# A change to a kernel

A Trainium2 kernel in raw Bass. Each change is traced through the code before it is run; then its result is given, and at the end why.

## The inputs

From the reference program:

~~~python
D_MODEL = 1024
BATCH = 1
SEQ = 512
DEPTH = 2
N_MIXERS = 2
N_RET_LAYERS = (DEPTH + 1) // 2
N_DIFF_LAYERS = DEPTH // 2
RMS_EPS = 1e-6
RET_HEADS = 4
RET_DK = D_MODEL // RET_HEADS
RET_DV = 2 * RET_DK
RET_CHUNK = 128
ROPE_BASE = 10000.0
RET_IN = 2 * RET_HEADS * RET_DK + 2 * RET_HEADS * RET_DV
DIFF_HEADS = 8
DIFF_DH = D_MODEL // (2 * DIFF_HEADS)
DIFF_DV = 2 * DIFF_DH
DIFF_IN = 4 * DIFF_HEADS * DIFF_DH + DIFF_HEADS * DIFF_DV
Q_BLOCK = 128
NEG_BIG = -1e30
REL_BUCKETS = 32
REL_MAX_EXACT = REL_BUCKETS // 2
REL_MAX_DIST = 128
D_FF = -(-8 * D_MODEL // (3 * 256)) * 256
kernel_name = "hybrid_retention_diffattn_sandwich"
_drawn_inputs = setup_inputs
def setup_inputs(seed: int = 0) -> dict:
    key = jax.random.key(seed)
    ks = jax.random.split(key, 12)
    f32 = jnp.float32
    nrm = jax.random.normal
    return {
        "x": nrm(ks[0], (BATCH, SEQ, D_MODEL), f32),
        "norm_gains": 1.0 + 0.05 * nrm(ks[1], (DEPTH, 4, D_MODEL), f32),
        "ret_w_in": nrm(ks[2], (N_RET_LAYERS, D_MODEL, RET_IN), f32) * D_MODEL ** -0.5,
        "ret_w_out": nrm(ks[3], (N_RET_LAYERS, RET_HEADS * RET_DV, D_MODEL), f32)
                     * (RET_HEADS * RET_DV) ** -0.5,
        "diff_w_in": nrm(ks[4], (N_DIFF_LAYERS, D_MODEL, DIFF_IN), f32) * D_MODEL ** -0.5,
        "diff_w_out": nrm(ks[5], (N_DIFF_LAYERS, DIFF_HEADS * DIFF_DV, D_MODEL), f32)
                      * (DIFF_HEADS * DIFF_DV) ** -0.5,
        "diff_lambda": 0.1 * nrm(ks[6], (N_DIFF_LAYERS, 4, DIFF_DH), f32),
        "diff_subln": 1.0 + 0.05 * nrm(ks[7], (N_DIFF_LAYERS, DIFF_DV), f32),
        "rel_bias_table": 0.5 * nrm(ks[8], (REL_BUCKETS, DIFF_HEADS), f32),
        "ffn_w_gate": nrm(ks[9], (DEPTH, D_MODEL, D_FF), f32) * D_MODEL ** -0.5,
        "ffn_w_up": nrm(ks[10], (DEPTH, D_MODEL, D_FF), f32) * D_MODEL ** -0.5,
        "ffn_w_down": nrm(ks[11], (DEPTH, D_FF, D_MODEL), f32) * D_FF ** -0.5,
    }
def setup_inputs(seed=0):
    import zlib
    import numpy as np
    out = dict(_drawn_inputs(seed))
    spreads = {}
    factors = {}
    for name, (base, spread) in spreads.items():
        noise = np.random.default_rng([zlib.crc32(name.encode()), seed]).standard_normal(out[name].shape)
        drawn = base * np.exp(spread * noise) if base else spread * noise
        out[name] = __import__('jax').numpy.asarray(drawn.astype(out[name].dtype))
    for name, factor in factors.items():
        out[name] = (out[name] * factor).astype(out[name].dtype)
    return out
~~~

## The kernel

This version passes the check below. Parts that the changes do not touch are left out, as marked.

~~~python
from contextlib import ExitStack
import concourse.bass as bass
import numpy as np
from concourse import mybir
F32 = mybir.dt.float32
F32R = mybir.dt.float32r
BF16 = mybir.dt.bfloat16
ACT = mybir.ActivationFunctionType
ALU = mybir.AluOpType
AX_X = mybir.AxisListType.X
P = 128
S = 512
D = 1024
ST = S // P
KT = D // P
EPS = 1e-6
BANK = 512
RET_HEADS = 4
RET_DK = D // RET_HEADS
RET_DV = 2 * RET_DK
DIFF_HEADS = 8
DIFF_DH = D // (2 * DIFF_HEADS)
DIFF_DV = 2 * DIFF_DH
GROUP = 2
GROUPS = DIFF_HEADS // GROUP
LAMBDA_INIT = 0.8 - 0.6 * float(np.exp(-0.3))
BUCKETS = 32
MASKED = 1e30
D_FF = -(-8 * D // (3 * 256)) * 256
FT = D_FF // P
UNIT = 2048
HALF = UNIT // 2
PACKED = S + 384 + P + 256
RET_OFF = {3: 0, 2: 512, 0: 896, 1: 1024}
OFF = {1: 0, 3: 256, 2: 768, 0: 1152}
RET_N = 6
RETO_U = RET_N * RET_HEADS
RETO_N = RET_HEADS * RET_DV // (2 * P)
FFN_N = FT // 2
GU_U = [RETO_U + RETO_N, 0]
DN_U = [GU_U[0] + 2 * FFN_N, 0]
DIFF_U = DN_U[0] + FFN_N
DIFF_N = 4
DIFFO_U = DIFF_U + DIFF_N * GROUPS
DIFFO_N = KT // 2
GU_U[1] = DIFFO_U + DIFFO_N
DN_U[1] = GU_U[1] + 2 * FFN_N
CLOSERS = [(RETO_U, RETO_N), (DN_U[0], FFN_N), (DIFFO_U, DIFFO_N), (DN_U[1], FFN_N)]
CLOSER_BASE = [sum(n for _, n in CLOSERS[:c]) for c in range(4)]
PRIME = 2
def build(nc, A, out):
    bias_rows = nc.dram_tensor("bias_rows", (DIFF_HEADS, 640), F32, kind="Internal").ap()
    bias_tiles = nc.dram_tensor("bias_tiles", (DIFF_HEADS, P, S), F32, kind="Internal").ap()
    with ExitStack() as ctx:
        def sb(name, shape, dt=F32, within=ctx):
            return within.enter_context(nc.sbuf_tensor(name, shape, dt))
        def sem(name):
            return ctx.enter_context(nc.semaphore(name))
# ... lines 59 to 93 left out
            spare_lo = sb("spare_lo", [P, UNIT], F32R, ffn)
            act_hi = [sb(f"act_hi{i}", [P, 2, S], F32R, ffn) for i in range(3)]
            act_lo = [sb(f"act_lo{i}", [P, 2, S], F32R, ffn) for i in range(3)]
        with ExitStack() as diff:
            oT = sb("oT", [P, KT, S], within=diff)
            q_hi = sb("q_hi", [P, GROUP, S], F32R, diff)
            q_lo = sb("q_lo", [P, GROUP, S], F32R, diff)
            k_hi = sb("k_hi", [P, GROUP, S], F32R, diff)
            k_lo = sb("k_lo", [P, GROUP, S], F32R, diff)
            v_hi = sb("v_hi", [P, ST, GROUP * DIFF_DV], F32R, diff)
            v_lo = sb("v_lo", [P, ST, GROUP * DIFF_DV], F32R, diff)
            o_n = [sb(f"o_n{j}", [P, ST, P], within=diff) for j in range(GROUP)]
            nbias = [sb(f"nbias{j}", [P, S], within=diff) for j in range(GROUP)]
            sb("under_spare", [P, 2 * UNIT], within=diff)
            aT_hi = sb("aT_hi", [P, PACKED], F32R, diff)
            aT_lo = sb("aT_lo", [P, PACKED], F32R, diff)
            lg0 = sb("lg0", [P, 2, PACKED], within=diff)
        lg = [lg0[:], tmp[:].rearrange("p a d -> p (a d)")[:, 0:2 * PACKED].rearrange("p (i n) -> p i n", i=2)]
        ps = ctx.enter_context(nc.psum_tensor("ps", [P, 8 * BANK], F32))
        def bank(b, n=1):
            return ps[:, b * BANK:(b + n) * BANK]
        def scores(t, i):
            at = 4 * BANK + 256 * i if t == 1 else 2 * BANK * i + OFF[t] - 256
            return ps[:, at:at + (t + 1) * P]
        turned_maps = ps[:, 4 * BANK + 256:7 * BANK]
        o_bank = (1, 3)
        oT_bank = ((5, 6), (6, 7))
        q_bank, k_bank, v_bank = (7, 0), (2, 7), (5, 6)
        raw_in = [sem(f"raw_in{i}") for i in range(2)]
        w_hi_made = sem("w_hi_made")
        w_split = sem("w_split")
        w_used = sem("w_used")
        w_pool = sem("w_pool")
        a_hi_made = sem("a_hi_made")
        a_split = sem("a_split")
        x_in = [sem(f"x_in{t}") for t in range(ST)]
        const_in = sem("const_in")
# ... lines 131 to 183 left out
        q_split = sem("q_split")
        k_hi_made = sem("k_hi_made")
        k_split = sem("k_split")
        v_hi_made = sem("v_hi_made")
        v_split = sem("v_split")
# ... lines 189 to 192 left out
        exp_made = sem("exp_made")
        recip_made = sem("recip_made")
        lam_scaled = sem("lam_scaled")
        e1_scaled = sem("e1_scaled")
        attn_made = sem("attn_made")
        a_turned = sem("a_turned")
        aT_hi_made = sem("aT_hi_made")
        aT_split = sem("aT_split")
        o_mm = sem("o_mm")
        o_sq = sem("o_sq")
        o_ssq = sem("o_ssq")
        o_ms = sem("o_ms")
        o_rstd = sem("o_rstd")
        o_normed = sem("o_normed")
        o_turned = sem("o_turned")
        oT_made = sem("oT_made")
        sil_made = sem("sil_made")
        hid_made = sem("hid_made")
        ret_in_w = A["ret_w_in"][0].rearrange("(k p) n -> p k n", p=P)
        diff_in_w = A["diff_w_in"][0].rearrange("(k p) n -> p k n", p=P)
        gate_w = [A["ffn_w_gate"][l].rearrange("(k p) n -> p k n", p=P) for l in range(2)]
        up_w = [A["ffn_w_up"][l].rearrange("(k p) n -> p k n", p=P) for l in range(2)]
        close_w = [w.rearrange("(k p) n -> p k n", p=P) for w in (
            A["ret_w_out"][0], A["ffn_w_down"][0], A["diff_w_out"][0], A["ffn_w_down"][1])]
        def turned_rows(c, t):
            b = 2 * (t % 2) if c == 0 else 2 * t
            return bank(b, 2).rearrange("p (k s) -> p k s", k=KT)
        def v_rows(t):
            return bank(v_bank[t // 2])[:, 256 * (t % 2):256 * (t % 2) + 256]
        def two_rows(half):
            return bank(v_bank[half]).rearrange("p (t n) -> p t n", t=2)
        def spread(src, n):
            return bass.AP(tensor=src.tensor, offset=src.offset, ap=[[0, P], [1, n]])
        def weight_parts(slot):
            return (w_hi[slot][:], w_lo[slot][:]) if slot < 2 else (spare_hi[:], spare_lo[:])
        def last_slots(c):
            a, b = (CLOSERS[c][0] + CLOSERS[c][1] - 1) % 2, (CLOSERS[c][0] + CLOSERS[c][1]) % 2
            return (b, 2, a, b) if c == 1 else (2, b, a, 2)
        def closing_steps(c, step, eng):
            n = CLOSERS[c][1]
            pairs = (n - 4) // 2
            step(0, 0)
            if pairs:
                with eng.Fori(0, pairs) as i:
                    for j in (1, 2):
                        step(2 * i + j, j)
            for i in range(1 + 2 * pairs, n - 3):
                step(i, i)
# ... lines 241 to 243 left out
            def load(u, slot, src, free=True):
                if free:
                    sp.wait_ge(w_split, u - 1 + PRIME)
                k, n = src.shape[1], src.shape[2]
                dst = raw[slot][:, 0:k * n].rearrange("p (k n) -> p k n", k=k)
                sp.dma_start(dst, src).then_inc(raw_in[slot], 16)
            def decay_of(h):
                sp.dma_start(decay[:], A["decay"][:, bass.ds(h * PACKED, PACKED)]).then_inc(decay_in, 16)
            def ret_columns(first, h, n, j=None):
                tiles = slice(0, KT) if j is None else slice(4 * j, 4 * j + 4)
                return ret_in_w[:, tiles, bass.ds(h * n + first, n)]
            def ret_units(h):
                u = 1 + RET_N * h
                load(u, 1, ret_columns(0, h, RET_DK))
                load(u + 1, 0, ret_columns(D, h, RET_DK))
                load(u + 2, 1, ret_columns(2 * D, h, RET_DV, 1))
                load(u + 3, 0, ret_columns(4 * D, h, RET_DV, 0))
                load(u + 4, 1, ret_columns(4 * D, h, RET_DV, 1))
# ... lines 262 to 277 left out
            def closing(c):
                u0, n = CLOSERS[c]
                def step(i, par):
                    load(u0 + i, (u0 + par) % 2, close_w[c][:, bass.ds(2 * i, 2), :])
                load(u0, u0 % 2, close_w[c][:, 0:2, :])
                gain = A["norm_gains"][c // 2]
                sp.wait_ge(pre_scaled, ST * (c + 1))
                if c:
                    sp.wait_ge(post_scaled, ST * c)
                else:
                    sp.wait_ge(qk_split, 2 * RET_HEADS)
                sp.dma_start(g_post[:], spread(gain[2 * (c % 2) + 1], D)).then_inc(gpost_in, 16)
                if c < 3:
                    nxt = A["norm_gains"][(c + 1) // 2][2 * ((c + 1) % 2)]
                    sp.dma_start(g_pre[:], spread(nxt, D)).then_inc(gpre_in, 16)
                def but_first(i, par):
                    if not (isinstance(i, int) and i == 0):
                        step(i, par)
                closing_steps(c, but_first, sp)
                for i in range(n - 3, n):
                    step(i, i)
            def gate_up(l):
                with sp.Fori(0, FFN_N) as i:
                    u = GU_U[l] + 2 * i
                    load(u, GU_U[l] % 2, gate_w[l][:, :, bass.ds(i * 256, 256)])
                    load(u + 1, (GU_U[l] + 1) % 2, up_w[l][:, :, bass.ds(i * 256, 256)])
            s0, s1 = DIFF_U % 2, (DIFF_U + 1) % 2
            def load_qk(u, g):
                load(u, s0, diff_in_w[:, :, bass.ds(g * 256, 256)])
                load(u + 1, s1, diff_in_w[:, :, bass.ds(g * 256 + D, 256)])
            def load_v(u, g):
                for j in range(2):
                    load(u + j, (s0, s1)[j], diff_in_w[:, 4 * j:4 * j + 4, bass.ds(g * 256 + 2 * D, 256)])
            def bias_tile(head, j):
                src = bias_tiles[bass.ds(head, 1)].rearrange("a p s -> (a p) s")
                sp.dma_start(nbias[j][:], src).then_inc(nbias_in[j], 16)
# ... lines 314 to 337 left out
        def _(pool):
# ... lines 339 to 341 left out
            def rsqrt(mean_sq, ms_sem, ms_n, out_ap, done, cols):
                nc.gpsimd.tensor_tensor(out_ap, mean_sq, eps[:, 0:cols], ALU.add).then_inc(ms_sem, 1)
                pool.wait_ge(ms_sem, ms_n)
                nc.gpsimd.tensor_tensor(out_ap, out_ap, expo[:, 0:cols], ALU.pow).then_inc(done, 1)
            def pre(c, t):
                pool.wait_ge(pre_ssq, ST * c + t + 1)
                rsqrt(ssq[:, 4 + t:5 + t], pre_ms, ST * c + t + 1, rstd[:, 4 + t:5 + t], pre_rstd, 1)
            def post(c, t):
                pool.wait_ge(post_ssq, ST * c + t + 1)
                rsqrt(ssq[:, t:t + 1], post_ms, ST * c + t + 1, rstd[:, t:t + 1], post_rstd, 1)
# ... lines 352 to 376 left out
            def scale_second(head, j):
                pool.wait_ge(lam_scaled, head + 1)
                for t in range(ST):
                    e1 = lg[j][:, 1, OFF[t]:OFF[t] + (t + 1) * P]
                    nc.gpsimd.tensor_tensor(e1, e1, stat[j][:, 20 + t:21 + t].to_broadcast([P, (t + 1) * P]),
                                            ALU.mult).then_inc(e1_scaled, 1)
            def o_norm(head, j):
                pool.wait_ge(o_ssq, head + 1)
                rsqrt(stat[j][:, 24:28], o_ms, head + 1, stat[j][:, 28:32], o_rstd, ST)
# ... lines 386 to 393 left out
        def _(act):
# ... lines 395 to 399 left out
            def prep(u, slot, high=None, used=None, size=UNIT):
                act.wait_ge(w_used, (u - 1 if used is None else used) + PRIME)
                act.wait_ge(raw_in[slot], 8 * (u - slot) + 16)
                high = w_hi[slot][:] if high is None else high
                nc.scalar.activation(high, raw[slot][:, 0:size], ACT.Copy).then_inc(w_hi_made, 1)
            def mean_square(src, col, done, before):
                for s, count in before:
                    if isinstance(count, int) and count == 0:
                        continue
                    act.wait_ge(s, count)
                n = src.shape[-1]
                nc.scalar.activation(junk[:, 0:n], src, ACT.Square, scale=n ** -0.5, accum_out=ssq[:, col:col + 1]).then_inc(done, 1)
            def pre_square(c, t):
                if c == 0:
                    act.wait_ge(x_in[t], 16)
                else:
                    act.wait_ge(x_added, ST * (c - 1) + t + 1)
                before = [(pre_ssq, ST * c + t)]
                if c:
                    before.append((post_ssq, ST * (c - 1) + (2, 2, 3, 4)[t]))
                mean_square(x[:, t, :], 4 + t, pre_ssq, before)
            def pre_high(c, t):
                act.wait_ge(pre_turned, ST * c + t + 1)
                nc.scalar.activation(h_hi[:, :, t * P:(t + 1) * P],
                                     turned_rows(c, t), ACT.Copy).then_inc(h_hi_made, 1)
            def post_square(c, t):
                if t < ST - 1:
                    act.wait_ge(row_done, (ST - 1) * c + t + 1)
                else:
                    act.wait_ge(w_used, CLOSERS[c][0] + CLOSERS[c][1] + PRIME)
                before = [(post_ssq, ST * c + t)]
                if c < 3:
                    before.append((pre_ssq, ST * (c + 1) + (0, 0, 2, 3)[t]))
                mean_square(bank(2 * t, 2), t, post_ssq, before)
# ... lines 434 to 454 left out
            def a_high(c, i, slot):
                src = (yT, hidden, oT, hidden)[c]
                nc.scalar.activation(act_hi[slot][:], src[:, bass.ds(2 * i, 2), :], ACT.Copy).then_inc(a_hi_made, 1)
            def closing(c):
                u0, n = CLOSERS[c]
                def step(i, par):
                    prep(u0 + i + 1, (u0 + par + 1) % 2)
                    a_high(c, i + 1, (u0 + par + 1) % 2)
                closing_steps(c, step, act)
                slots = last_slots(c)
                a_high(c, n - 2, 2)
                prep(u0 + n - 2, (u0 + n) % 2, weight_parts(slots[0])[0], used=u0 + n - 4 if slots[0] == 2 else None)
                prep(u0 + n - 1, (u0 + n - 1) % 2, weight_parts(slots[1])[0], used=u0 + n - 3)
                a_high(c, n - 1, (u0 + n) % 2)
                boundary(c)
            def gate_up(l):
                def step(i, first=False, last=False):
                    u = GU_U[l] + 2 * i
                    if first:
# ... lines 474 to 504 left out
            act.dma_start(bias_tiles, diagonals).then_inc(bias_spread, 16)
            def ret_head(h, last=False):
                u = 1 + RET_N * h
                for j in range(2):
                    prep(u + 1 + j, j)
                    act.wait_ge(rot_made, 2 * h + 1 + j)
                    nc.scalar.activation(qk_hi[:, 2 * j:2 * j + 2, :], tmp[:, 0, :].rearrange("p (a s) -> p a s", a=2),
                                         ACT.Copy).then_inc(qk_hi_made, 1)
                prep(u + 3, 0)
                for t in range(ST):
                    if t < ST - 1:
                        act.wait_ge(rv_row, (ST - 1) * h + t + 1)
                    else:
                        act.wait_ge(w_used, u + 3 + PRIME)
                    nc.scalar.activation(rv_hi[:, t, :], bank(4 + t), ACT.Copy).then_inc(rv_hi_made, 1)
                prep(u + 4, 1)
                act.wait_ge(inner_made, h + 1)
                nc.scalar.activation(in_hi[:], tmp[:].rearrange("p a d -> p (a d)")[:, 0:PACKED],
                                     ACT.Copy).then_inc(inner_hi_made, 1)
                prep(u + 5, 0)
                for t in range(ST):
# ... lines 526 to 529 left out
                for t in range(ST):
                    if t < ST - 1:
                        act.wait_ge(gate_row, (ST - 1) * h + t + 1)
                    else:
                        act.wait_ge(w_used, u + 5 + PRIME)
                    nc.scalar.activation(gated[:, t, :], bank(4 + t), ACT.Silu).then_inc(gate_made, 1)
                if not last:
                    prep(u + 6, 1)
                for t in range(ST):
                    act.wait_ge(y_turned, ST * h + t + 1)
                    nc.scalar.activation(yT[:, bass.ds(4 * h, 4), t * P:(t + 1) * P],
                                         bank(t).rearrange("p (a s) -> p a s", a=4), ACT.Copy).then_inc(yT_made, 1)
            with act.Fori(0, RET_HEADS - 1) as h:
                ret_head(h)
            ret_head(RET_HEADS - 1, last=True)
            closing(0)
            gate_up(0)
            closing(1)
            def q_high(j, b):
                nc.scalar.activation(q_hi[:, j, :], bank(b), ACT.Copy, scale=-(DIFF_DH ** -0.5)).then_inc(q_hi_made, 1)
            def k_high(j, b):
                nc.scalar.activation(k_hi[:, j, :], bank(b), ACT.Copy).then_inc(k_hi_made, 1)
            def v_high(half):
                nc.scalar.activation(v_hi[:, 2 * half:2 * half + 2, :], two_rows(half), ACT.Copy).then_inc(v_hi_made, 1)
            def exps(head, j):
                for n, (t, i) in enumerate(ORDER):
                    act.wait_ge(lg_made, 8 * head + n + 1)
                    e = lg[j][:, i, OFF[t]:OFF[t] + (t + 1) * P]
                    nc.scalar.activation(e, e, ACT.Exp, bias=stat[j][:, 4 * i + t:4 * i + t + 1], scale=-1.0,
                                         accum_out=stat[j][:, 8 + 4 * i + t:9 + 4 * i + t]).then_inc(exp_made, 1)
            def aT_high(head):
                act.wait_ge(a_turned, head + 1)
                nc.scalar.activation(aT_hi[:], turned_maps, ACT.Copy).then_inc(aT_hi_made, 1)
            def o_square(head, j):
                act.wait_ge(o_mm, head + 1)
                nc.scalar.activation(o_n[j][:], bank(o_bank[j]).rearrange("p (a d) -> p a d", a=ST),
                                     ACT.Square, scale=DIFF_DV ** -0.5).then_inc(o_sq, 1)
            def oT_copy(head, j, b):
                act.wait_ge(o_turned, head + 1)
                nc.scalar.activation(oT[:, bass.ds(head, 1), :].rearrange("p a s -> p (a s)"), bank(b), ACT.Copy,
                                     scale=subg[:, 1:2]).then_inc(oT_made, 1)
            s0, s1 = DIFF_U % 2, (DIFF_U + 1) % 2
            def prep_v(u, used):
                prep(u, s0, spare_hi[:, 0:HALF], used, HALF)
                prep(u + 1, s1, spare_hi[:, HALF:UNIT], used, HALF)
            act.wait_ge(w_used, DIFF_U + 1 + PRIME)
# ... lines 576 to 626 left out
        def _(dve):
            nc.vector.memset(rel[BUCKETS:BUCKETS + 1, :], MASKED).then_inc(set_up, 1)
            dve.sem_inc(w_split, PRIME)
            dve.sem_inc(w_used, PRIME)
            dve.sem_inc(hid_made, 1)
            dve.sem_inc(yT_made, ST)
            dve.sem_inc(oT_made, 1)
            def low(out_ap, whole, high, done):
                nc.vector.tensor_tensor(out_ap, whole, high.bitcast(F32), ALU.subtract).then_inc(done, 1)
            def prep(u, slot, place=None):
                high, rest = weight_parts(slot if place is None else place)
                dve.wait_ge(w_hi_made, u + 1)
                low(rest, raw[slot][:], high, w_split)
            def pre_scale(c, t):
                dve.wait_ge(pre_rstd, ST * c + t + 1)
                if t == 0:
                    dve.wait_ge(gpre_in, 16 * (c + 1))
                if c == 0 and t >= 1:
                    dve.wait_ge(pre_turned, t)
                if c and t == 1:
                    dve.wait_ge(x_added, ST * (c - 1) + 1)
                if c and t == 2:
                    dve.wait_ge(pre_turned, ST * c + 1)
                nc.vector.scalar_tensor_tensor(out=tmp[:, pre_place(c, t), :], in0=x[:, t, :], scalar=rstd[:, 4 + t:5 + t],
                                               in1=g_pre[:], op0=ALU.mult, op1=ALU.mult).then_inc(pre_scaled, 1)
            def pre_low(c, t):
                dve.wait_ge(h_hi_made, ST * c + t + 1)
                low(h_lo[:, :, t * P:(t + 1) * P], turned_rows(c, t),
                    h_hi[:, :, t * P:(t + 1) * P], h_split)
            def post_scale(c, t):
                dve.wait_ge(post_rstd, ST * c + t + 1)
                if t == 0:
                    dve.wait_ge(gpost_in, 16 * (c + 1))
                if t >= 2:
                    dve.wait_ge(x_added, ST * c + t)
                if t == 3 and c < 3:
                    dve.wait_ge(pre_turned, ST * (c + 1) + 2)
                nc.vector.scalar_tensor_tensor(out=tmp[:, POST_PLACE[t], :], in0=bank(2 * t, 2),
                                               scalar=rstd[:, t:t + 1], in1=g_post[:],
                                               op0=ALU.mult, op1=ALU.mult).then_inc(post_scaled, 1)
            def post_add(c, t):
                dve.wait_ge(post_scaled, ST * c + t + 1)
                dve.wait_ge(x_added, ST * c + t)
                nc.vector.tensor_tensor(x[:, t, :], x[:, t, :], tmp[:, POST_PLACE[t], :], ALU.add).then_inc(x_added, 1)
            def boundary(c):
                for t in range(2 if c < 3 else ST):
# ... lines 673 to 695 left out
            def a_low(c, i, slot):
                src = (yT, hidden, oT, hidden)[c]
                dve.wait_ge(a_hi_made, CLOSER_BASE[c] + i + 1)
                low(act_lo[slot][:], src[:, bass.ds(2 * i, 2), :], act_hi[slot][:], a_split)
            def closing(c):
                u0, n = CLOSERS[c]
                def step(i, par):
                    prep(u0 + i + 1, (u0 + par + 1) % 2)
                    a_low(c, i + 1, (u0 + par + 1) % 2)
                closing_steps(c, step, dve)
                slots = last_slots(c)
                a_low(c, n - 2, 2)
                prep(u0 + n - 2, (u0 + n) % 2, slots[0])
                prep(u0 + n - 1, (u0 + n - 1) % 2, slots[1])
                a_low(c, n - 1, (u0 + n) % 2)
                boundary(c)
            def gate_up(l):
                def step(i, first=False, last=False):
                    u = GU_U[l] + 2 * i
                    if not first:
                        prep(u + 1, (GU_U[l] + 1) % 2)
                    prep(u + 2, GU_U[l] % 2)
                    if last:
                        a_low(2 * l + 1, 0, (u + 2) % 2)
                    dve.wait_ge(sil_made, FFN_N * l + i + 1)
                    dve.wait_ge(w_used, u + 2 + PRIME)
                    nc.vector.tensor_tensor(hidden[:, bass.ds(2 * i, 2), :], sil[:],
                                            bank(2, 2).rearrange("p (a s) -> p a s", a=2), ALU.mult)\
                        .then_inc(hid_made, 1)
# ... lines 725 to 736 left out
            dve.wait_ge(bias_mm, 1)
            nc.vector.tensor_copy(tmp[0:DIFF_HEADS, 1, 0:640], ps[0:DIFF_HEADS, 6 * BANK:6 * BANK + 640]).then_inc(bias_cp, 1)
            pre_low(0, 3)
            prep(1, 1)
            dve.wait_ge(lam_in, 32)
            lt = tmp[:, 1, 640:640 + 4 * DIFF_DH]
            for i in range(2):
                a, b = lt[:, 128 * i:128 * i + 64], lt[:, 128 * i + 64:128 * i + 128]
                nc.vector.tensor_tensor_reduce(out=junk[:, 64 * i:64 * i + 64],
                                               in0=a, in1=b, scale=1.0, scalar=0.0,
                                               op0=ALU.mult, op1=ALU.add, accum_out=lam[:, i:i + 1]).then_inc(lam_sum, 1)
            dve.wait_ge(lam_exp, 1)
            nc.vector.tensor_tensor(lam[:, 4:5], lam[:, 3:4], lam[:, 2:3], ALU.subtract).then_inc(lam_made, 1)
            nc.vector.tensor_scalar(subg[:, 1:2], subg[:, 0:1], 1.0 - LAMBDA_INIT, None, ALU.mult).then_inc(lam_made, 1)
            dve.wait_ge(lam_made, 2)
            nc.vector.tensor_scalar(lam[:, 5:6], lam[:, 4:5], -LAMBDA_INIT, None, ALU.add).then_inc(lam_made, 1)
            dve.wait_ge(bias_stored, 16)
            dve.wait_ge(cs_in, 16)
            def ret_head(h, last=False):
                u = 1 + RET_N * h
                ac = tmp[:, 0, :].rearrange("p (a s) -> p a s", a=2)
                bd = tmp[:, 1, :].rearrange("p (a s) -> p a s", a=2)
                for j in range(2):
# ... lines 760 to 766 left out
                    nc.vector.tensor_tensor(ac[:, 1, :], x1, cs[:, 1, :], ALU.mult)
                    nc.vector.tensor_tensor(bd[:, 1, :], x2, cs[:, 0, :], ALU.mult).then_inc(rot_mul, 1)
                    dve.wait_ge(rot_mul, 2 * h + 1 + j)
                    nc.vector.tensor_tensor(ac[:, 0, :], ac[:, 0, :], bd[:, 0, :], ALU.subtract)
                    nc.vector.tensor_tensor(ac[:, 1, :], ac[:, 1, :], bd[:, 1, :], ALU.add).then_inc(rot_made, 1)
                    dve.wait_ge(qk_hi_made, 2 * h + 1 + j)
                    low(qk_lo[:, 2 * j:2 * j + 2, :], ac, qk_hi[:, 2 * j:2 * j + 2, :], qk_split)
# ... lines 774 to 780 left out
                inner = tmp[:].rearrange("p a d -> p (a d)")[:, 0:PACKED]
                nc.vector.tensor_tensor(inner, ps[:, 0:PACKED], decay[:], ALU.mult).then_inc(inner_made, 1)
                dve.wait_ge(inner_hi_made, h + 1)
                low(in_lo[:], inner, in_hi[:], inner_split)
# ... lines 785 to 800 left out
            def q_low(head, j, b):
                dve.wait_ge(q_hi_made, head + 1)
                nc.vector.scalar_tensor_tensor(out=q_lo[:, j, :], in0=bank(b), scalar=-(DIFF_DH ** -0.5),
                                               in1=q_hi[:, j, :].bitcast(F32), op0=ALU.mult,
                                               op1=ALU.subtract).then_inc(q_split, 1)
            def k_low(head, j, b):
                dve.wait_ge(k_hi_made, head + 1)
                low(k_lo[:, j, :], bank(b), k_hi[:, j, :], k_split)
            def v_low(g, half):
                dve.wait_ge(v_hi_made, 2 * g + half + 1)
                at = slice(2 * half, 2 * half + 2)
                low(v_lo[:, at, :], two_rows(half), v_hi[:, at, :], v_split)
            def logits(head, j):
                dve.wait_ge(qk_mm, head + 1)
                dve.wait_ge(nbias_in[j], 8 * (head - j) + 16)
                nc.vector.memset(stat[j][:, 32:33], 0.0).then_inc(inputs_seen, 1)
                dve.wait_ge(lam_made, 3)
                for n, (t, i) in enumerate(ORDER):
                    w = (t + 1) * P
                    nc.vector.tensor_tensor_reduce(out=lg[j][:, i, OFF[t]:OFF[t] + w], in0=scores(t, i),
                                                   in1=nbias[j][:, S - w:S], scale=1.0, scalar=3e38,
                                                   op0=ALU.add, op1=ALU.min,
                                                   accum_out=stat[j][:, 4 * i + t:4 * i + t + 1]).then_inc(lg_made, 1)
            def over_sums(head, j):
                st = stat[j]
                dve.wait_ge(inputs_seen, head + 1)
                dve.wait_ge(exp_made, 8 * head + 8)
                nc.vector.reciprocal(st[:, 16:24], st[:, 8:16]).then_inc(recip_made, 1)
                dve.wait_ge(recip_made, head + 1)
                nc.vector.tensor_scalar(st[:, 20:24], st[:, 20:24], lam[:, 5:6], None, ALU.mult).then_inc(lam_scaled, 1)
            def attn(head, j):
                for t in range(ST):
                    dve.wait_ge(e1_scaled, ST * head + t + 1)
                    w = (t + 1) * P
                    e0, e1 = (lg[j][:, i, OFF[t]:OFF[t] + w] for i in range(2))
                    nc.vector.scalar_tensor_tensor(out=e0, in0=e0, scalar=stat[j][:, 16 + t:17 + t], in1=e1,
                                                   op0=ALU.mult, op1=ALU.add).then_inc(attn_made, 1)
            def aT_low(head):
                dve.wait_ge(aT_hi_made, head + 1)
                low(aT_lo[:], turned_maps, aT_hi[:], aT_split)
            def o_norm(head, j):
                st = stat[j]
                dve.wait_ge(o_sq, head + 1)
                nc.vector.tensor_reduce(st[:, 24:28], o_n[j][:], AX_X, ALU.add).then_inc(o_ssq, 1)
                dve.wait_ge(o_rstd, head + 1)
                nc.vector.tensor_tensor(o_n[j][:], bank(o_bank[j]).rearrange("p (a d) -> p a d", a=ST),
                                        st[:, 28:32].unsqueeze(2).to_broadcast([P, ST, P]), ALU.mult)\
                    .then_inc(o_normed, 1)
            s0, s1 = DIFF_U % 2, (DIFF_U + 1) % 2
            def prep_v(u):
                for j, at in enumerate((slice(0, HALF), slice(HALF, UNIT))):
                    dve.wait_ge(w_hi_made, u + j + 1)
                    low(spare_lo[:, at], raw[(s0, s1)[j]][:, 0:HALF], spare_hi[:, at], w_split)
            for j in range(GROUP):
                q_low(j, j, j)
# ... lines 856 to 858 left out
            with dve.Fori(0, GROUPS - 1) as g:
# ... lines 860 to 865 left out
                v_low(g, 0)
                attn(head, 0)
                v_low(g, 1)
                logits(head + 1, 1)
                q_low(head + 2, 0, q_bank[0])
                over_sums(head + 1, 1)
                aT_low(head)
                attn(head + 1, 1)
                q_low(head + 3, 1, q_bank[1])
                aT_low(head + 1)
                o_norm(head, 0)
                prep_v(u + 4)
                k_low(head + 2, 0, k_bank[0])
                o_norm(head + 1, 1)
                k_low(head + 3, 1, k_bank[1])
            g, head = GROUPS - 1, DIFF_HEADS - GROUP
            logits(head, 0)
            prep(DIFFO_U, s0)
            over_sums(head, 0)
            v_low(g, 0)
            attn(head, 0)
            logits(head + 1, 1)
            v_low(g, 1)
            aT_low(head)
            over_sums(head + 1, 1)
            attn(head + 1, 1)
            o_norm(head, 0)
            aT_low(head + 1)
            a_low(2, 0, DIFFO_U % 2)
            o_norm(head + 1, 1)
            closing(2)
            gate_up(1)
            closing(3)
        @block.tensor
        def _(pe):
            def three(out_ap, a_hi, a_lo, b_hi, b_lo, start, stop):
                nc.tensor.matmul(out_ap, a_hi, b_hi, start=start, stop=False)
                nc.tensor.matmul(out_ap, a_hi, b_lo, start=False, stop=False)
                return nc.tensor.matmul(out_ap, a_lo, b_hi, start=False, stop=stop)
            def column_tile(w, m, out_bank, cols=slice(0, S)):
                wh, wl = (x.rearrange("p (k n) -> p k n", k=KT)[:, :, m * P:(m + 1) * P] for x in w)
                for k in range(KT):
                    mm = three(bank(out_bank)[:, cols], wh[:, k, :], wl[:, k, :], h_hi[:, k, cols], h_lo[:, k, cols],
                               k == 0, k == KT - 1)
                return mm
            def columns(u, slot, banks):
                pe.wait_ge(w_split, u + 1 + PRIME)
                for m in range(2):
                    mm = column_tile(weight_parts(slot), m, banks[m])
                mm.then_inc(w_used, 1)
            def row_tile(w, t, tiles, out_ap, n, first):
                wh, wl = (x.rearrange("p (k n) -> p k n", k=tiles) for x in w)
                at = slice(t * P, (t + 1) * P)
                for k in range(tiles):
                    kk = first + k
                    mm = three(out_ap, h_hi[:, kk, at], h_lo[:, kk, at], wh[:, k, :], wl[:, k, :], kk == 0, kk == KT - 1)
                return mm
            def ret_rows(u, slot, half, before=None, row_sem=None):
                pe.wait_ge(w_split, u + 1 + PRIME)
                for t in range(ST):
                    if before:
                        before(t)
                    mm = row_tile(weight_parts(slot), t, 4, bank(4 + t), RET_DV, 4 * half)
                    if row_sem is not None and t < ST - 1:
                        mm.then_inc(row_sem, 1)
                mm.then_inc(w_used, 1)
            def turn_rows(c, t):
                pe.wait_ge(pre_scaled, ST * c + t + 1)
                if c == 0 and t >= 2:
                    pe.wait_ge(h_split, t - 1)
                rows = turned_rows(c, t)
                for k in range(KT):
                    mm = nc.tensor.transpose(rows[:, k, :], tmp[:, pre_place(c, t), k * P:(k + 1) * P], ident[:])
                mm.then_inc(pre_turned, 1)
            def closing(c, order, between=None):
                u0, n = CLOSERS[c]
                def row(i, slot, act_slot, t, start=False, stop=False):
                    wh, wl = (w.rearrange("p (k n) -> p k n", k=2) for w in weight_parts(slot))
                    at = slice(t * P, (t + 1) * P)
                    for k in range(2):
                        for half in range(2):
                            cols = slice(half * BANK, (half + 1) * BANK)
                            mm = three(bank(2 * t + half), act_hi[act_slot][:, k, at], act_lo[act_slot][:, k, at],
                                       wh[:, k, cols], wl[:, k, cols], start and k == 0, stop and k == 1)
                    return mm
                def ready(i):
                    pe.wait_ge(w_split, u0 + i + 1 + PRIME)
                    pe.wait_ge(a_split, CLOSER_BASE[c] + i + 1)
                def step(i, par):
                    ready(i)
                    first = isinstance(i, int) and i == 0
                    slot = (u0 + par) % 2
                    for m, t in enumerate(order if first else range(ST)):
                        if first and between:
                            between(m)
                        mm = row(i, slot, slot, t, first)
                    mm.then_inc(w_used, 1)
                closing_steps(c, step, pe)
                slots = last_slots(c)
                places = ((slots[2], slots[2]), (slots[0], 2), (slots[1], (u0 + n) % 2))
                for m, t in LAST_ROWS:
                    if t == 0:
                        ready(n - 3 + m)
                    if c < 3 and (m, t) == (2, 2):
                        turn_rows(c + 1, 0)
                    if c < 3 and (m, t) == (1, 3):
                        turn_rows(c + 1, 1)
                    mm = row(n - 3 + m, *places[m], t, stop=m == 2)
                    if t == ST - 1:
                        mm.then_inc(w_used, 1)
                    elif m == 2:
                        mm.then_inc(row_done, 1)
            def after_closing(c):
                u = CLOSERS[c][0] + CLOSERS[c][1]
                for half in range(2):
                    cols = slice(half * 256, half * 256 + 256)
                    pe.wait_ge(h_split, ST * (c + 1) + 2 * half + 2)
                    for j in range(2):
                        pe.wait_ge(w_split, u + j + 1 + PRIME)
# ... lines 985 to 991 left out
            def gate_up(l):
                after_closing(2 * l)
                pe.wait_ge(sil_made, FFN_N * l + 1)
                with pe.Fori(1, FFN_N) as i:
                    u = GU_U[l] + 2 * i
                    columns(u, GU_U[l] % 2, (0, 1))
                    pe.wait_ge(hid_made, 1 + FFN_N * l + i)
                    columns(u + 1, (GU_U[l] + 1) % 2, (2, 3))
                    pe.wait_ge(sil_made, FFN_N * l + i + 1)
# ... lines 1001 to 1009 left out
            def first_rows(t):
                pe.wait_ge(h_split, t + 1)
                if t == 2:
                    pe.wait_ge(bias_cp, 1)
# ... lines 1014 to 1020 left out
            def turn_y(h):
                for t in range(ST):
                    pe.wait_ge(y_made, ST * h + t + 1)
                    for a in range(4):
                        mm = nc.tensor.transpose(bank(t)[:, a * P:(a + 1) * P], gated[:, t, a * P:(a + 1) * P], ident[:])
                    mm.then_inc(y_turned, 1)
            def ret_head(h, last=False):
                u = 1 + RET_N * h
                pe.wait_ge(yT_made, ST * h + ST)
# ... lines 1030 to 1051 left out
                    def before(t):
                        pe.wait_ge(gate_made, ST * h + t + 1)
                        if t == ST - 1:
                            turn_y(h)
# ... lines 1056 to 1060 left out
            def between_ret(m):
                if m < 2:
                    pe.wait_ge(gate_made, ST * h + 2 * m + 2)
                if m == 1:
                    turn_y(h)
                if m >= 2:
                    pe.wait_ge(yT_made, ST * RET_HEADS + 2 * (m - 1))
            def between_ffn(l):
                def between(m):
                    if m == 2:
                        pe.wait_ge(hid_made, 1 + FFN_N * (l + 1))
                return between
# ... lines 1073 to 1075 left out
            def attention_scores(head, j):
                pe.wait_ge(q_split, head + 1)
                pe.wait_ge(k_split, head + 1)
                for n, pair in enumerate(PAIRS):
# ... lines 1080 to 1090 left out
            def turn_maps(head, j):
                for t in range(ST):
                    pe.wait_ge(attn_made, ST * head + t + 1)
                    for k in range(t + 1):
                        at = slice(OFF[t] + k * P, OFF[t] + (k + 1) * P)
                        mm = nc.tensor.transpose(turned_maps[:, at], lg[j][:, 0, at], ident[:])
                mm.then_inc(a_turned, 1)
            def attention_out(head, j):
                pe.wait_ge(aT_split, head + 1)
                for t in range(ST):
                    o = bank(o_bank[j])[:, t * P:(t + 1) * P]
                    for k in range(t + 1):
                        at = slice(OFF[t] + k * P, OFF[t] + (k + 1) * P)
                        dv = slice(j * DIFF_DV, (j + 1) * DIFF_DV)
                        mm = three(o, aT_hi[:, at], aT_lo[:, at], v_hi[:, k, dv], v_lo[:, k, dv], k == 0, k == t)
                mm.then_inc(o_mm, 1)
            def turn_o(head, j, b):
                pe.wait_ge(o_normed, head + 1)
                for t in range(ST):
                    mm = nc.tensor.transpose(bank(b)[:, t * P:(t + 1) * P], o_n[j][:, t, :], ident[:])
                mm.then_inc(o_turned, 1)
            def v_tiles(half):
                for t in (2 * half, 2 * half + 1):
                    mm = row_tile(weight_parts(2), t, KT, v_rows(t), 256, 0)
                return mm
            s0, s1 = DIFF_U % 2, (DIFF_U + 1) % 2
            after_closing(1)
            pe.wait_ge(k_split, GROUP)
            with pe.Fori(0, GROUPS - 1) as g:
                u = DIFF_U + 2 + DIFF_N * g
# ... lines 1121 to 1128 left out
                pe.wait_ge(w_split, u + 3 + PRIME)
                column_tile(weight_parts(s0), 0, q_bank[0]).then_inc(q_tile, 1)
                pe.wait_ge(v_split, 2 * g + 2)
                pe.wait_ge(lg_made, 8 * head + 16)
                turn_maps(head, 0)
                column_tile(weight_parts(s0), 1, q_bank[1]).then_inc(w_used, 1)
                attention_out(head, 0)
                turn_maps(head + 1, 1)
                pe.wait_ge(w_split, u + 4 + PRIME)
                column_tile(weight_parts(s1), 0, k_bank[0]).then_inc(k_tile, 1)
                attention_out(head + 1, 1)
                pe.wait_ge(q_split, head + 3)
                column_tile(weight_parts(s1), 1, k_bank[1]).then_inc(w_used, 1)
                for j in range(GROUP):
                    turn_o(head + j, j, oT_bank[0][j])
            g, head, u = GROUPS - 1, DIFF_HEADS - GROUP, DIFFO_U - 2
            attention_scores(head, 0)
            pe.wait_ge(oT_made, head + 1)
            pe.wait_ge(w_split, u + 2 + PRIME)
            v_tiles(0).then_inc(v_half, 1)
            pe.wait_ge(lg_made, 8 * head + 8)
            attention_scores(head + 1, 1)
            v_tiles(1).then_inc(w_used, 2)
            pe.wait_ge(v_split, 2 * g + 2)
            pe.wait_ge(lg_made, 8 * head + 16)
            turn_maps(head, 0)
            attention_out(head, 0)
            turn_maps(head + 1, 1)
            attention_out(head + 1, 1)
            def between_diff(m):
                if m == 2:
                    for j in range(GROUP):
                        turn_o(head + j, j, oT_bank[1][j])
                if m == 3:
                    pe.wait_ge(oT_made, DIFF_HEADS + 1)
            pe.wait_ge(o_normed, head + 1)
            closing(2, (0, 2, 1, 3), between_diff)
            gate_up(1)
            closing(3, (2, 3, 0, 1), between_ffn(1))
LAST_ROWS = [(0, 0), (0, 1), (1, 0), (1, 1), (2, 0), (2, 1), (0, 2), (1, 2), (0, 3), (2, 2), (1, 3), (2, 3)]
POST_PLACE = (0, 1, 1, 0)
def pre_place(c, t):
    return 2 if c == 0 else (2, 0, 2, 1)[t]
PAIRS = [[(1, 0), (0, 1)], [(3, 0), (3, 1)], [(2, 0), (2, 1)], [(0, 0), (1, 1)]]
ORDER = sum(PAIRS, [])
def constants():
    f32 = np.float32
    half = RET_DK // 2
# ... lines 1177 to 1185 left out
        at = RET_OFF[ST - 1 - m]
# ... lines 1187 to 1197 left out
NAMES = ["x", "norm_gains", "ret_w_in", "ret_w_out", "diff_w_in", "diff_w_out", "diff_lambda", "diff_subln",
         "rel_bias_table", "ffn_w_gate", "ffn_w_up", "ffn_w_down"]
def kernel(**inputs):
# ... lines 1201 to 1204 left out
    for name, a in [*((n, inputs[n]) for n in NAMES), *constants().items()]:
        a = np.ascontiguousarray(a)
        arrays[f"in_{name}"] = a
        args[name] = nc.dram_tensor(f"in_{name}", a.shape, mybir.dt.from_np(a.dtype), kind="ExternalInput").ap()
    out = nc.dram_tensor("out", (1, S, D), F32, kind="ExternalOutput").ap()
# ... lines 1210 to 1213 left out
~~~

## The check

Each version is built for the chip and then run in the instruction-level simulator with its race detector on. The run must end, and the outputs must be finite and agree with the reference within bounds. A version can fail by a data race, a semaphore race, a deadlock, NaN or inf, wrong values, a read of memory that it has not written, or a refusal by the build. The simulator fills memory that was never written with NaN and refuses most reads of bytes that still belong to an earlier tile.

## Change 1, to the kernel above

~~~diff
--- before.py
+++ after.py
@@ -100,8 +100,7 @@
             q_lo = sb("q_lo", [P, GROUP, S], F32R, diff)
             k_hi = sb("k_hi", [P, GROUP, S], F32R, diff)
             k_lo = sb("k_lo", [P, GROUP, S], F32R, diff)
-            v_hi = sb("v_hi", [P, ST, GROUP * DIFF_DV], F32R, diff)
-            v_lo = sb("v_lo", [P, ST, GROUP * DIFF_DV], F32R, diff)
+            v_parts = sb("v_parts", [P, ST, GROUP, 2, DIFF_DV], F32R, diff)
             o_n = [sb(f"o_n{j}", [P, ST, P], within=diff) for j in range(GROUP)]
             nbias = [sb(f"nbias{j}", [P, S], within=diff) for j in range(GROUP)]
             sb("under_spare", [P, 2 * UNIT], within=diff)
@@ -116,9 +115,9 @@
             at = 4 * BANK + 256 * i if t == 1 else 2 * BANK * i + OFF[t] - 256
             return ps[:, at:at + (t + 1) * P]
         turned_maps = ps[:, 4 * BANK + 256:7 * BANK]
-        o_bank = (1, 3)
+        o_bank = (1, 5)
         oT_bank = ((5, 6), (6, 7))
-        q_bank, k_bank, v_bank = (7, 0), (2, 7), (5, 6)
+        q_bank, k_bank, v_bank = (7, 0), (7, 0), (5, 6)
         raw_in = [sem(f"raw_in{i}") for i in range(2)]
         w_hi_made = sem("w_hi_made")
         w_split = sem("w_split")
@@ -199,6 +198,7 @@
         aT_hi_made = sem("aT_hi_made")
         aT_split = sem("aT_split")
         o_mm = sem("o_mm")
+        o_summed = sem("o_summed")
         o_sq = sem("o_sq")
         o_ssq = sem("o_ssq")
         o_ms = sem("o_ms")
@@ -220,7 +220,9 @@
         def v_rows(t):
             return bank(v_bank[t // 2])[:, 256 * (t % 2):256 * (t % 2) + 256]
         def two_rows(half):
-            return bank(v_bank[half]).rearrange("p (t n) -> p t n", t=2)
+            return bank(v_bank[half]).rearrange("p (t j n) -> p t j n", t=2, j=GROUP)
+        def o_part(j, part):
+            return bank(o_bank[j], 2).rearrange("p (t a d) -> p t a d", t=ST, a=2)[:, :, part, :]
         def spread(src, n):
             return bass.AP(tensor=src.tensor, offset=src.offset, ap=[[0, P], [1, n]])
         def weight_parts(slot):
@@ -550,7 +552,7 @@
             def k_high(j, b):
                 nc.scalar.activation(k_hi[:, j, :], bank(b), ACT.Copy).then_inc(k_hi_made, 1)
             def v_high(half):
-                nc.scalar.activation(v_hi[:, 2 * half:2 * half + 2, :], two_rows(half), ACT.Copy).then_inc(v_hi_made, 1)
+                nc.scalar.activation(v_parts[:, 2 * half:2 * half + 2, :, 0, :], two_rows(half), ACT.Copy).then_inc(v_hi_made, 1)
             def exps(head, j):
                 for n, (t, i) in enumerate(ORDER):
                     act.wait_ge(lg_made, 8 * head + n + 1)
@@ -561,9 +563,8 @@
                 act.wait_ge(a_turned, head + 1)
                 nc.scalar.activation(aT_hi[:], turned_maps, ACT.Copy).then_inc(aT_hi_made, 1)
             def o_square(head, j):
-                act.wait_ge(o_mm, head + 1)
-                nc.scalar.activation(o_n[j][:], bank(o_bank[j]).rearrange("p (a d) -> p a d", a=ST),
-                                     ACT.Square, scale=DIFF_DV ** -0.5).then_inc(o_sq, 1)
+                act.wait_ge(o_summed, head + 1)
+                nc.scalar.activation(o_part(j, 0), o_n[j][:], ACT.Square, scale=DIFF_DV ** -0.5).then_inc(o_sq, 1)
             def oT_copy(head, j, b):
                 act.wait_ge(o_turned, head + 1)
                 nc.scalar.activation(oT[:, bass.ds(head, 1), :].rearrange("p a s -> p (a s)"), bank(b), ACT.Copy,
@@ -809,7 +810,7 @@
             def v_low(g, half):
                 dve.wait_ge(v_hi_made, 2 * g + half + 1)
                 at = slice(2 * half, 2 * half + 2)
-                low(v_lo[:, at, :], two_rows(half), v_hi[:, at, :], v_split)
+                low(v_parts[:, at, :, 1, :], two_rows(half), v_parts[:, at, :, 0, :], v_split)
             def logits(head, j):
                 dve.wait_ge(qk_mm, head + 1)
                 dve.wait_ge(nbias_in[j], 8 * (head - j) + 16)
@@ -838,12 +839,16 @@
             def aT_low(head):
                 dve.wait_ge(aT_hi_made, head + 1)
                 low(aT_lo[:], turned_maps, aT_hi[:], aT_split)
+            def o_sum(head, j):
+                dve.wait_ge(o_mm, head + 1)
+                parts = bank(o_bank[j], 2).rearrange("p (t a d) -> p t d a", t=ST, a=2)
+                nc.vector.tensor_reduce(o_n[j][:], parts, AX_X, ALU.add).then_inc(o_summed, 1)
             def o_norm(head, j):
                 st = stat[j]
                 dve.wait_ge(o_sq, head + 1)
-                nc.vector.tensor_reduce(st[:, 24:28], o_n[j][:], AX_X, ALU.add).then_inc(o_ssq, 1)
+                nc.vector.tensor_reduce(st[:, 24:28], o_part(j, 0), AX_X, ALU.add).then_inc(o_ssq, 1)
                 dve.wait_ge(o_rstd, head + 1)
-                nc.vector.tensor_tensor(o_n[j][:], bank(o_bank[j]).rearrange("p (a d) -> p a d", a=ST),
+                nc.vector.tensor_tensor(o_n[j][:], o_n[j][:],
                                         st[:, 28:32].unsqueeze(2).to_broadcast([P, ST, P]), ALU.mult)\
                     .then_inc(o_normed, 1)
             s0, s1 = DIFF_U % 2, (DIFF_U + 1) % 2
@@ -872,9 +877,11 @@
                 aT_low(head)
                 attn(head + 1, 1)
                 q_low(head + 3, 1, q_bank[1])
+                o_sum(head, 0)
                 aT_low(head + 1)
                 o_norm(head, 0)
                 prep_v(u + 4)
+                o_sum(head + 1, 1)
                 k_low(head + 2, 0, k_bank[0])
                 o_norm(head + 1, 1)
                 k_low(head + 3, 1, k_bank[1])
@@ -889,8 +896,10 @@
             aT_low(head)
             over_sums(head + 1, 1)
             attn(head + 1, 1)
+            o_sum(head, 0)
+            aT_low(head + 1)
             o_norm(head, 0)
-            aT_low(head + 1)
+            o_sum(head + 1, 1)
             a_low(2, 0, DIFFO_U % 2)
             o_norm(head + 1, 1)
             closing(2)
@@ -1098,11 +1107,12 @@
             def attention_out(head, j):
                 pe.wait_ge(aT_split, head + 1)
                 for t in range(ST):
-                    o = bank(o_bank[j])[:, t * P:(t + 1) * P]
+                    o = bank(o_bank[j], 2)[:, t * 2 * P:(t + 1) * 2 * P]
                     for k in range(t + 1):
                         at = slice(OFF[t] + k * P, OFF[t] + (k + 1) * P)
-                        dv = slice(j * DIFF_DV, (j + 1) * DIFF_DV)
-                        mm = three(o, aT_hi[:, at], aT_lo[:, at], v_hi[:, k, dv], v_lo[:, k, dv], k == 0, k == t)
+                        v = v_parts[:, k, j].rearrange("p a d -> p (a d)")
+                        nc.tensor.matmul(o, aT_hi[:, at], v, start=k == 0, stop=False)
+                        mm = nc.tensor.matmul(o, aT_lo[:, at], v, start=False, stop=k == t)
                 mm.then_inc(o_mm, 1)
             def turn_o(head, j, b):
                 pe.wait_ge(o_normed, head + 1)
@@ -1135,10 +1145,12 @@
                 attention_out(head, 0)
                 turn_maps(head + 1, 1)
                 pe.wait_ge(w_split, u + 4 + PRIME)
+                pe.wait_ge(q_split, head + 3)
                 column_tile(weight_parts(s1), 0, k_bank[0]).then_inc(k_tile, 1)
                 attention_out(head + 1, 1)
-                pe.wait_ge(q_split, head + 3)
+                pe.wait_ge(q_split, head + 4)
                 column_tile(weight_parts(s1), 1, k_bank[1]).then_inc(w_used, 1)
+                pe.wait_ge(o_normed, head + 2)
                 for j in range(GROUP):
                     turn_o(head + j, j, oT_bank[0][j])
             g, head, u = GROUPS - 1, DIFF_HEADS - GROUP, DIFFO_U - 2
@@ -1156,6 +1168,8 @@
             turn_maps(head + 1, 1)
             attention_out(head + 1, 1)
             def between_diff(m):
+                if m == 1:
+                    pe.wait_ge(o_normed, head + 2)
                 if m == 2:
                     for j in range(GROUP):
                         turn_o(head + j, j, oT_bank[1][j])
~~~

### Trace

1. Hunks in diff order.
- `v_hi`/`v_lo` become one `v_parts` [P,4,2,2,128] F32R.
- `o_bank` goes from (1,3) to (1,5), now two banks each. `k_bank` goes from (2,7) to (7,0).
- New semaphore `o_summed`. `two_rows` gains a j axis, and `o_part` is a view of the two-bank output.
- `v_high`/`v_low` write parts 0 and 1 of `v_parts`.
- `o_square` waits `o_summed`, reads `o_n` and writes PSUM `o_part(j, 0)`.
- New `o_sum` on VectorE; `o_norm` reduces `o_part` and scales `o_n` in place.
- VectorE order: `o_sum` calls are inserted in loop and tail, and `aT_low(head + 1)` moves before `o_norm(head, 0)` in the tail.
- `attention_out` uses two matmuls of 256 columns.
- TensorE waits: `q_split` head+3 and head+4, `o_normed` head+2 before `turn_o`, and `o_normed` head+2 in `between_diff` at m=1.

2. Space and coverage of `v_parts`. The old pair held 2·4·256 = 2048 words per partition; the new one holds 4·2·2·128 = 2048, so there is no growth. `v_high(0)` and `v_high(1)` fill part 0 for all four t and both j, and `v_low` fills part 1. TensorE waits `v_split` ≥ 2g+2 before `turn_maps(head, 0)`, hence before any v read. The name and the bytes both close.

3. Matmul shape. `v_parts[:, k, j]` is [P,2,128] contiguous, flattened to 256 columns. The output for t is `[t*256, (t+1)*256)` of two banks, so t=0,1 lie in the first bank and t=2,3 in the second. No output crosses a bank. Does the start of t=1 damage t=0? By the Trainium skill's page on PSUM, the first flag clears bits over the bank, not data, and t=0 has ended by then. The parts give hi·hi, hi·lo, lo·hi and lo·lo; their sum is the intended product with one more small term. Values are sound.

4. `o_sum`. The view "p t d a" is [P,4,128,2] with steps 256, 1, 128; reducing X gives [P,4,128], which fits `o_n[j]`. It has one PSUM input and an fp32 SBUF output, legal on VectorE. `o_square` writes fp32 to PSUM from ScalarE, legal too. `v_low` has one PSUM tensor input and three free dims (2,2,128), which suits a three-dim pattern.

5. Order around `o_n`. `o_sum` waits `o_mm` ≥ head+1, `o_square` waits `o_summed`, and `o_norm` waits `o_sq`, so the in-place scaling follows ScalarE's read and, through it, `o_sum`'s write. Could the next group's `o_sum` overwrite `o_n` while `turn_o` reads it? `turn_o` precedes the next `attention_out` on TensorE, and matmuls complete in program order, so the later `o_mm` covers it.

6. Banks 1,2 for j=0. Their earlier contents are scores: `scores(3,1)` is at 1024, bank 2, and `scores(2,0)` at 512, bank 1. TensorE waits `lg_made` ≥ 8·head+16 before `turn_maps(head, 0)`, so both heads' scores have been read. Closed.

7. Banks 5,6 for j=1. `turned_maps` covers the second half of bank 4 and banks 5,6. `attention_out(head+1, 1)` waits `aT_split` ≥ head+2, which follows both `aT_high` and `aT_low` reads. Then `turn_o(head, 0, 5)` would overwrite head+1's output, but the new `o_normed` ≥ head+2 stands before the loop. The final `o_normed` operation follows the reduce through `o_rstd`. In the tail, m=0 uses banks 0,1 behind `o_normed` ≥ head+1; m=1 takes t=2, banks 4,5, behind `o_normed` ≥ head+2; m=2 turns into 6,7 afterwards. Closed.

8. Can the new waits deadlock? VectorE: `q_low(head+3)`, `o_sum(head)`, `aT_low(head+1)`, `o_norm(head)`, `prep_v`, `o_sum(head+1)`, `k_low(head+2)`, `o_norm(head+1)`, `k_low(head+3)`. TensorE: `attention_out(head)`, `turn_maps(head+1)`, `q_split` head+3, k tile 0, `attention_out(head+1)`, `q_split` head+4, k tile 1, `o_normed` head+2. Each VectorE wait is fed by an earlier TensorE item. ScalarE's call order lies in the omitted lines 576 to 626, so a cycle through `o_square` cannot be ruled out from print, but no printed line makes one.

9. Bank 7 and bank 0 between q and k. Take g=0, head=0. q tile 0 goes to bank 7, read by `q_low(2)`, which raises `q_split` to 3. k tile 0 reuses bank 7 after `q_split` ≥ 3. q tile 1 is in bank 0, read by `q_low(3)`, `q_split` 4; k tile 1 reuses bank 0 after `q_split` ≥ 4. Closed within the trip.

10. Who protects k tile 1 in bank 0 after that? Its readers are `k_high` and `k_low(3, 1, 0)`, the latter the last item of VectorE's body, after `o_norm(1, 1)`; it makes `k_split` 4. TensorE next waits `o_normed` ≥ 2, turns o, and reaches scores for head 2, whose waits are `q_split` ≥ 3 and `k_split` ≥ 3. The count 3 comes from `k_low(2, 0)`, one item group earlier. `scores(3,0)` starts at 0+OFF[3]-256 = 0, filling bank 0. Neither `o_normed` 2 nor `k_split` 3 covers the read of bank 0 by `k_low(3)`.

11. Was this covered before? Then k tile 1 sat in bank 7, outside scores, and bank 2 held k tile 0, covered by `k_split` ≥ head+1. Bank 0's q tile 1 was covered because `q_low(head+3)` precedes `k_low(head+2)` on VectorE. So the old waits sufficed, and the move removes that property.

12. The last crossing is printed more fully. After trip g=2 (head=4), `attention_scores(6, 0)` follows `turn_o` directly. It waits `k_split` ≥ 7, while `k_low(7, 1, 0)` raises it to 8. `pe.wait_ge(oT_made, head + 1)` comes only after the scores. VectorE's next `logits(6, 0)` waits `qk_mm`, so it orders nothing earlier. The first pair uses banks 4 and 3; the second pair writes bank 0. Lines 1080 to 1090 inside the pair loop are unseen; the two printed waits do not order the access. Middle trip g=1: waits 5 against a needed 6, with lines 1121 to 1128 unseen.

13. Weighing. The arithmetic, the space and the wide output banks close. The fault met first is TensorE's score write into bank 0 at the trip change, against the reads of `k_high`/`k_low(head+3)`. That is an unordered overwrite and a same-bank access by two engines. Wrong k values could follow, but the race would be reported first. The remaining doubt is an unseen wait in `attention_scores`. The forecast is a data race.

Verdict before the run: it fails with a data race (chance of passing: 17 in 100).

### Result

The version failed with a data race.

~~~text
PsumBankConflict: PSUM bank conflict (core 0): PE WRITE(ps) and the earlier Activation READ(ps) both use PSUM bank 0, partitions 0-31, and nothing orders them: the earlier instruction is Activation instruction #248 and engine PE is only synchronized with Activation instructions through #247.
Prior Instruction I-1267 : ACT Activation wait:S[w_used]>=R[Activation_tmp_1264] out=[dt.float32r@k_hi_set+512:[[1024, 128], [1, 512]]] in=[dt.float32@ps_set:[[4096, 128], [1, 512]], 0, 1, 0] func=ActivationFunctionType.Copy  update:S[k_hi_made]++1
Current Instruction I-4523 :  PE Matmult out=[dt.float32@ps_set:[[4096, 128], [1, 512]]] in=[dt.float32r@k_hi_set:[[1024, 64], [1, 512]], dt.float32r@q_hi_set+384:[[1024, 64], [1, 128]]] start_tensor_calc=True stop_tensor_calc=False tile_size=(64, 128) tile_position=(0, 0) 
~~~

## Trying a fix

Steps 10 and 12 found this fault: Activation #248, I-1267, is `k_high` reading k tile 1 from bank 0, and I-4523 is `scores(3, 0)`. `k_split` at `head + 1` covers only #247. The first head of each pair must wait for `head + 2`.

~~~diff
--- before.py
+++ after.py
@@ -1085,5 +1085,5 @@
             def attention_scores(head, j):
                 pe.wait_ge(q_split, head + 1)
-                pe.wait_ge(k_split, head + 1)
+                pe.wait_ge(k_split, head + 2 - j)
                 for n, pair in enumerate(PAIRS):
                     if n == len(PAIRS) - 1:
~~~

For `j = 0` the count now includes `k_low` of the pair's second head, which follows its `k_high`, so both bank 0 reads precede the scores; `j = 1` keeps its count. The counts 2, 4, 6 and 8 are all reached without those scores, and the first is already waited for as `GROUP`. Bank 7 and the output banks close as traced. The remaining risk is a later fault that rests on ScalarE's left-out call order. Chance of passing: 86 in 100.

The patched version passed the check.

The run confirms that `head + 2 - j` cures the overwrite in the simulator; the patched version was not run on a chip. `scores(1, 0)` and `scores(0, 1)`, in banks 4 and 3, now also wait, an overlap given up. "Must wait" is too strong: a wait just before `scores(3, 0)` would order it too. "Covers only #247" reads too much: the message names no semaphore for that count.

## Why change 1 failed

An engine may overwrite what another engine reads from a PSUM bank only when a count it waited for follows the last such read. The rule is the checker's, and the Trainium skill's PSUM page agrees: two engines in one bank and quadrant at once collide, and the read returns wrong data. Before the change the second k tile lay in bank 7, outside the scores. Nothing orders them on a chip either, so a late read would also take scores for k.

The trace in hindsight. Step 10 decided it, and step 11 correctly names the earlier protection. The checker stopped at the ScalarE reader, `k_high`; step 13 listed it beside `k_low`. Steps 8, 12 and 13 left doubts on omitted lines: the failing run settles that no unseen wait, in `attention_scores` or before it, orders this read before the score write. The patched version settles that the `o_summed` chain, kept unchanged there, does not deadlock.

To carry over. When a tile moves to another PSUM bank, list the next writer of that bank and check that its semaphore count reaches the last reader of the moved tile, not only of the tile that was there before.
